# A change to a kernel

A Trainium2 kernel in Tile for eight cores. Each change is traced through the code before it is run; then its result is given, and at the end why.

## The inputs

From the reference program:

~~~python
D_MODEL = 1024
BATCH = 1
SEQ = 1024
DEPTH = 1
N_META = 16
CHUNK = 64
HG_HEADS = 4
HG_DK = 128
HG_DV = 128
GDN_HEADS = 4
GDN_DK = 128
GDN_DV = 128
CONV_W = 4
HG_WIDTH = HG_HEADS * HG_DK
GDN_WIDTH = GDN_HEADS * GDN_DV
D_MIX = HG_WIDTH + GDN_WIDTH
IN_COLS = 4 * HG_WIDTH + 4 * GDN_WIDTH + 2 * GDN_HEADS
EPS = 1e-6
kernel_name = "hymba_hgrn2_gated_deltanet_layer"
_drawn_inputs = setup_float32
def setup_float32(seed: int = 0) -> dict:
    key = jax.random.key(0)
    ks = jax.random.split(key, 14)
    f32 = jnp.float32
    x = jax.random.normal(ks[0], (BATCH, SEQ, D_MODEL), f32)
    meta_tokens = jax.random.normal(ks[1], (N_META, D_MODEL), f32)
    norm_w = 1.0 + 0.02 * jax.random.normal(ks[2], (DEPTH, D_MODEL), f32)
    w_in = jax.random.normal(ks[3], (DEPTH, D_MODEL, IN_COLS), f32) * D_MODEL ** -0.5
    conv_w = jax.random.normal(ks[4], (DEPTH, CONV_W, 3 * GDN_WIDTH), f32) * CONV_W ** -0.5
    hg_lb_logits = 0.5 * jax.random.normal(ks[5], (DEPTH + 1, HG_WIDTH), f32)
    hg_norm_w = 1.0 + 0.02 * jax.random.normal(ks[6], (DEPTH, HG_DV), f32)
    gdn_A_log = jnp.log(jax.random.uniform(ks[7], (DEPTH, GDN_HEADS), f32, 1.0, 16.0))
    dt = jnp.exp(jax.random.uniform(ks[8], (DEPTH, GDN_HEADS), f32, jnp.log(0.001), jnp.log(0.1)))
    gdn_dt_bias = dt + jnp.log(-jnp.expm1(-dt))
    gdn_norm_w = 1.0 + 0.02 * jax.random.normal(ks[9], (DEPTH, GDN_DV), f32)
    w_out = jax.random.normal(ks[10], (DEPTH, D_MIX, D_MODEL), f32) * D_MIX ** -0.5
    final_norm_w = 1.0 + 0.02 * jax.random.normal(ks[11], (D_MODEL,), f32)
    return {"x": x, "meta_tokens": meta_tokens, "norm_w": norm_w, "w_in": w_in, "conv_w": conv_w,
            "hg_lb_logits": hg_lb_logits, "hg_norm_w": hg_norm_w, "gdn_A_log": gdn_A_log,
            "gdn_dt_bias": gdn_dt_bias, "gdn_norm_w": gdn_norm_w, "w_out": w_out,
            "final_norm_w": final_norm_w}
def setup_float32(seed=0):
    import zlib
    import numpy as np
    out = dict(_drawn_inputs(seed))
    spreads = {}
    factors = {'norm_w': 3.43, 'hg_norm_w': 7.387, 'gdn_norm_w': 7.229, 'final_norm_w': 2.829}
    for name, (base, spread) in spreads.items():
        noise = np.random.default_rng([zlib.crc32(name.encode()), seed]).standard_normal(out[name].shape)
        drawn = base * np.exp(spread * noise) if base else spread * noise
        out[name] = __import__('jax').numpy.asarray(drawn.astype(out[name].dtype))
    for name, factor in factors.items():
        out[name] = (out[name] * factor).astype(out[name].dtype)
    return out
def setup_inputs():
    return {k: jnp.asarray(v).astype(jnp.bfloat16) for k, v in setup_float32(0).items()}
~~~

## The kernel

This version passes the check below. Parts that the changes do not touch are left out, as marked.

~~~python
import numpy as np
from concourse import mybir, bass
from concourse.libnrt import PhysicalAddress, get_dma_mask_from_physical, logical_to_physical_core_id
ACT = mybir.ActivationFunctionType
ALU = mybir.AluOpType
BF = mybir.dt.bfloat16
F32 = mybir.dt.float32
U16 = mybir.dt.uint16
NEG = -30000.0
SET_SILU = "silu_and_others"
SET_LNEXP = "natural_log_exp_and_others"
SET_EXP = "exp_and_others"
T = 528
NT = 264
EPS = 1e-6
def input_shard_spec():
    return {}
def _rank_target(arm, rank):
    l = arm.logical
    t = logical_to_physical_core_id(l - l % 8 + rank, arm.node_id_4)
    pa = PhysicalAddress.from_phys(t, node_id=arm.node_id_4)
    return pa.pnc, pa.rid, get_dma_mask_from_physical(arm.pa.phys, t)
# ... lines 23 to 55 left out
def kernel(tc, ins, outs):
    with tc.manual_schedule():
        _kernel(tc, ins, outs)
def _kernel(tc, ins, outs):
    nc = tc.nc
    out = outs[0]
    V, S, G, PE, SP = nc.vector, nc.scalar, nc.gpsimd, nc.tensor, nc.sync
# ... lines 63 to 67 left out
    with ExitStack() as es:
# ... lines 69 to 72 left out
        def sb(name, shape, dt=BF):
            return P1.tile(shape, dt, name=name)
        def psb(name):
            return psP.tile([128, 512], F32, name=name, tag="b")
        def ps(name, shape=(128, 512), dt=F32):
            return psM.tile(list(shape), dt, name=name, tag="m")
        cw = cb_np.shape[1]
        CB = sb("CB", [128, cw])
        CF = sb("CF", [128, 24], F32)
        def C(k):
            o, n = off[k]
            return CB[:, o:o + n]
        ident = C("ident")
# ... lines 86 to 96 left out
        wvab = sb("wvab", [128, 8, 130])
        n0 = off["sel"][0] + 16
        S.dma_start(out=CB[:, 0:n0], in_=cb_d[:, 0:n0])
        S.dma_start(out=xp[16:32, :], in_=x[0, 496:512, :])
# ... lines 101 to 108 left out
        def load_w(name, base, t=None):
            if t is None:
                t = sb("w_" + name, [128, 8, 128])
            wraw[name] = t
            SP.dma_start(out=t[:, :, 0:128], in_=w_in[0, :, bass.ds(j128 + base, 128)].rearrange("(k p) c -> p k c", p=128))
        def load_x(i):
            SP.dma_start(out=xt[i][:], in_=x[0, bass.ds(half * 512 + 128 * i, 128), :])
# ... lines 116 to 123 left out
        SP.dma_start(out=prm[57:58, :], in_=ins["gdn_norm_w"][:, :])
        load_w("gq", 2048)
        load_w("gv", 3072)
        SP.dma_start(out=wab8[:], in_=w_in[0, :, 4096:4104].rearrange("(k p) c -> p k c", p=128))
        load_w("v", 1024, wvab)
        SP.dma_start(out=ald[:, 0, :], in_=ins["gdn_A_log"][0:1, :].to_broadcast([128, 4]))
        SP.dma_start(out=ald[:, 1, :], in_=ins["gdn_dt_bias"][0:1, :].to_broadcast([128, 4]))
# ... lines 131 to 143 left out
        raw = {}
        for nm in ("gk", "gq", "gv"):
            raw[nm] = sb("raw_" + nm, [128, 3 + T])
            G.memset(raw[nm][:, 0:3], 0.0)
# ... lines 148 to 152 left out
        AT = sb("AT", [128, 4, 128])
        gout = sb("gout", [128, 7, 1024])
        LV = (1, 2, 4, 8, 16, 32, 64)
# ... lines 156 to 163 left out
        def eps_rsqrt(o, ssq, n, parts):
            t = P2.tile([128, 1], F32, name="rs_t", tag="rs_t")
            S.activation(t[0:parts], ssq, ACT.Ln, scale=1.0 / n, bias=epst[0:parts])
            S.activation(o, t[0:parts], ACT.Exp, scale=-0.5)
        dg = {}
        for nm in ("gk", "gq", "gv"):
            for tap in range(4):
                dg[nm, tap] = sb("dg_%s%d" % (nm, tap), [128, 128])
        def conv_diag(nm, eng):
            g = {"gq": 0, "gk": 1, "gv": 2}[nm]
            for tap in range(4):
                c = 3 * tap + g
                eng.tensor_scalar(dg[nm, tap][:], ident, cvw[:, c:c + 1], 1.0, op0=ALU.mult, op1=ALU.mult)
        uT = sb("uT", [128, 8, T])
        scrA = sb("scrA", [128, 1024])
        ssq = sb("ssq", [128, 5], F32)
        rs = sb("rs", [128, 5], F32)
        rsb = sb("rsb", [128, 2, 5])
        rst = sb("rst", [128, 5], F32)
        RB = sb("RB", [128, T], F32)
        selm = sb("selm", [32, 16])
        rbp = {}
        uts = {}
        def x_sq(i):
            xx, n = (xp, 32) if i == 0 else (xt[i - 1], 128)
            S.activation(scrA[0:n], xx[:], ACT.Square, accum_out=ssq[0:n, i:i + 1])
        def x_rs(a, b):
            t = P2.tile([128, 5], F32, name="rs_x", tag="rs_x")
            S.activation(t[:, a:b], ssq[:, a:b], ACT.Ln, scale=1.0 / 1024, bias=epst[:])
            S.activation(rs[:, a:b], t[:, a:b], ACT.Exp, scale=-0.5)
        def x_split(a, b):
            V.tensor_copy(rsb[:, 0, a:b], rs[:, a:b])
            V.tensor_tensor(rsb[:, 1, a:b], rs[:, a:b], rsb[:, 0, a:b], op=ALU.subtract)
        def x_rb(h):
            p = rbp[h] = ps("rb%d" % h)
            parts = [(0, 0, 32, selm[:]), (16, 1, 128, ident), (144, 2, 128, ident[:, 0:120])] if h == 0 else \
                [(0, 2, 128, ident[:, 120:128]), (8, 3, 128, ident), (136, 4, 128, ident)]
            for o, c, k, r in parts:
                n = r.shape[-1]
                for i in range(2):
                    PE.matmul(p[:, o:o + n], lhsT=rsb[0:k, i, c:c + 1].to_broadcast([k, 128]), rhs=r, start=(i == 0), stop=(i == 1), skip_group_check=True)
            if h == 0:
                for i in range(2):
                    PE.matmul(p[0:16, 300:301], lhsT=selm[:], rhs=rsb[0:32, i, 0:1], start=(i == 0), stop=(i == 1), skip_group_check=True)
        def x_rbc(h):
            S.copy(RB[:, h * NT:(h + 1) * NT], rbp[h][:, 0:NT])
            if h == 0:
                S.copy(rst[0:16, 4:5], rbp[0][0:16, 300:301])
        def x_tr(i):
            if i < 4:
                pt = ps("pt%d" % i, (128, 8, 128), BF)
                for k in range(8):
                    PE.transpose(pt[:, k, :], xt[i][:, k * 128:(k + 1) * 128], ident)
            else:
                pt = ps("ptp", (128, 8, 16), F32)
                for k in range(8):
                    PE.matmul(pt[:, k, :], lhsT=xp[0:32, k * 128:(k + 1) * 128], rhs=selm[:], start=True, stop=True)
            uts[i] = pt
        def x_ev(i):
            o, n = (16 + 128 * i, 128) if i < 4 else (0, 16)
            V.tensor_tensor(uT[:, :, o:o + n], uts[i][:], nwb[:].unsqueeze(2).to_broadcast([128, 8, n]), op=ALU.mult)
        def proj_half(w, p, h):
            for k in range(8):
                PE.matmul(p, lhsT=w[:, k, 0:128], rhs=uT[:, k, h * NT:(h + 1) * NT], start=(k == 0), stop=(k == 7))
        pjs = {}
        def proj_raw_pe(nm, h):
            pjs[nm, h] = ps("pj_%s%d" % (nm, h), (128, NT))
            proj_half(wraw[nm], pjs[nm, h][:], h)
        def raw_evac(nm, h):
            V.tensor_tensor(raw[nm][:, 3 + h * NT:3 + (h + 1) * NT], pjs[nm, h][:], RB[:, h * NT:(h + 1) * NT], op=ALU.mult)
        def proj_raw(nm, h):
            proj_raw_pe(nm, h)
            raw_evac(nm, h)
        cvT = {nm: sb(nm + "T", [128, T]) for nm in ("gk", "gq", "gv")}
        def conv_half(nm, h):
            pcv = ps("cv_%s%d" % (nm, h), (128, NT))
            for tap in range(4):
                PE.matmul(pcv[:], lhsT=dg[nm, tap][:], rhs=raw[nm][:, h * NT + tap:h * NT + tap + NT], start=(tap == 0), stop=(tap == 3))
            S.activation(cvT[nm][:, h * NT:(h + 1) * NT], pcv[:], ACT.Silu)
        cq = sb("cq", [128, T], F32)
        def conv_v(h, taps=range(4), E=None):
            E = E or V
            o = cq[:, h * NT:(h + 1) * NT]
            for tap in taps:
                i = raw["gq"][:, h * NT + tap:h * NT + tap + NT]
                w = cvw[:, 3 * tap:3 * tap + 1]
                if tap == 0:
                    E.tensor_scalar(o, i, w, 1.0, op0=ALU.mult, op1=ALU.mult)
                else:
                    E.scalar_tensor_tensor(o, i, w, o, op0=ALU.mult, op1=ALU.add)
        def silu_q(h):
            S.activation(cvT["gq"][:, h * NT:(h + 1) * NT], cq[:, h * NT:(h + 1) * NT], ACT.Silu)
        def warm(n):
            pw_ = ps("pwarm")
            for _ in range(n):
                PE.matmul(pw_[:], lhsT=wz[:, 0:128], rhs=wz[:], start=True, stop=True)
        G.memset(ssq[:], 1.0)
        G.memset(gout[:], 0.0)
        for b in LV:
            G.memset(Zt[b][:], 0.0)
        G.memset(AT[:], 0.0)
        vh = sb("vh", [128, 5, 128])
        Am = sb("Am", [128, 5, 128])
        kdB = sb("kdB", [128, 5, 128])
        ukv = sb("ukv", [128, 5, 256])
        uw = sb("uw", [128, 5, 256])
        KinT = sb("KinT", [128, 5, 128])
        ZX = {b: sb("ZX%d" % b, [128, 128]) for b in (1, 2, 4, 8)}
        WXs = sb("WXs", [128, 2, 128])
        def dummy(t, n, w=512):
            for _ in range(n):
                PE.matmul(t[:, 0:w], lhsT=wz[:, 0:128], rhs=wz[:, 0:w], start=True, stop=True)
        x_sq(0)
        x_sq(1)
        x_sq(2)
        x_rs(0, 3)
        x_sq(3)
        x_sq(4)
        x_rs(3, 5)
        warm(6)
        pn = ps("pn", (128, 8), BF)
        PE.transpose(pn[:], prn[:], ident[0:8, 0:8])
        V.tensor_copy(nwb[:], pn[:])
        V.tensor_copy(mcol[:].unsqueeze(2), CF[0:32, 0:24].rearrange("p (a r) -> p a r", a=3)[:, 1:2, bass.ds(vp, 1)])
        V.tensor_scalar(selm[:], C("sel")[0:32, :], mcol[:], None, op0=ALU.mult)
        x_tr(0)
        x_tr(4)
        x_tr(1)
        x_ev(0)
        x_ev(4)
        x_ev(1)
        x_tr(2)
        x_split(0, 3)
        x_ev(2)
        proj_raw_pe("gk", 0)
        pp = psb("pp")[:, 0:29].bitcast(BF)
        PE.transpose(pp, prm[:], ident[0:58, 0:58])
        x_tr(3)
        V.tensor_copy(pc[:], pp)
        V.tensor_copy(cvw[:].unsqueeze(2), pc[:, 0:48].rearrange("p (a h) -> p a h", h=4)[:, :, bass.ds(jv, 1)])
        conv_diag("gk", G)
        conv_diag("gq", G)
        for t in (vh, Am, kdB, ukv, uw, KinT):
            G.memset(t[:, 4, :], 0.0)
        for b in (1, 2, 4, 8):
            G.memset(ZX[b][:], 0.0)
        G.memset(WXs[:], 0.0)
        x_ev(3)
        x_rb(0)
        x_rbc(0)
        S.preload_act_table_set(SET_SILU)
        x_split(3, 5)
        V.tensor_copy(rst[:, 0:4], rs[:, 1:5])
        raw_evac("gk", 0)
        proj_raw("gq", 0)
        for g in range(2):
            V.tensor_copy(wvab[:, :, 128 + g:129 + g], wab8[:, :, bass.ds(jv + 4 * g, 1)])
        conv_v(0, (0, 1))
        x_rb(1)
        x_rbc(1)
        proj_raw("gq", 1)
        conv_v(0, (2, 3))
        silu_q(0)
        conv_half("gk", 0)
        proj_raw("gk", 1)
        pvt = [psb("pv0"), psb("pv1")]
        def pv_mm(c):
            o, n = chunks[c]
            bnk, col = (c // 2, 130 * (c % 2)) if c < 4 else (0, 260)
            for k in range(8):
                PE.matmul(pvt[bnk][:, col:col + 130], lhsT=uT[:, k, o:o + 128], rhs=wvab[:, k, :], start=(k == 0), stop=(k == 7))
        chunks = [(16 + 128 * c, 128) for c in range(4)] + [(0, 16)]
        conv_half("gq", 1)
        pv_mm(4)
        conv_half("gk", 1)
        V.tensor_copy(msel[:].unsqueeze(2), CF[:, 0:24].rearrange("p (a r) -> p a r", a=3)[:, :, bass.ds(vp, 1)])
        dtm = sb("dtm", [128, 2, 1], F32)
        V.memset(dtm[:], 0.0)
        V.tensor_copy(dtm[:, 0, :], ald[:, 1, bass.ds(jv, 1)])
        V.tensor_copy(lbd2[:].unsqueeze(2), pc[:, 48:56].rearrange("p (a h) -> p a h", h=4)[:, :, bass.ds(jv, 1)])
        lbt = sb("lbt", [128, 4], F32)
        V.tensor_tensor(lbt[:, 0:1], lbd2[:, 0:1], lbd2[:, 1:2], op=ALU.subtract)
        G.tensor_scalar(pc[:, 56:57], pc[:, 56:57], 0.25, 1.0, op0=ALU.mult, op1=ALU.mult)
        G.tensor_scalar(pc[:, 57:58], pc[:, 57:58], 0.5, 1.0, op0=ALU.mult, op1=ALU.mult)
        V.tensor_scalar(lbt[:, 0:1], lbt[:, 0:1], 43.0, -43.0, op0=ALU.min, op1=ALU.max)
        G.memset(smask[:], 1.0)
        G.memset(smask[:, 0:1], 0.0)
        G.memset(smask[:, 16:T].rearrange("p (c n) -> p c n", n=128)[:, :, 0:1], 0.0)
        conv_diag("gv", G)
        SP.dma_start(out=xr[0:64, :], in_=x[0, bass.ds(pid * 64, 64), :])
        SP.dma_start(out=xr[64:128, :], in_=x[0, bass.ds(pid * 64 + 512, 64), :])
        SP.dma_start(out=fnw[:], in_=ins["final_norm_w"][:].unsqueeze(0).to_broadcast([128, 1024]))
        kT, qT, vgT = cvT["gk"], cvT["gq"], cvT["gv"]
        sqk = sb("sqk", [128, T])
        sqq = sb("sqq", [128, T])
        V.tensor_tensor(sqk[:], kT[:], kT[:], op=ALU.mult)
        V.tensor_tensor(sqq[:], qT[:], qT[:], op=ALU.mult)
        S.preload_act_table_set(SET_LNEXP)
        qh = sb("qh", [128, T])
        kf = sb("kf", [128, T], F32)
        kh = sb("kh", [128, T])
        fE = sb("fE", [128, T], F32)
        for c in range(4):
            pv_mm(c)
        pst = ps("pst")
        for c, (o, n) in enumerate(chunks):
            PE.matmul(pst[:, c:c + 1], lhsT=sqk[:, o:o + 128], rhs=C("ones")[:, 0:1], start=True, stop=True)
            PE.matmul(pst[:, 5 + c:6 + c], lhsT=sqq[:, o:o + 128], rhs=C("ones")[:, 0:1], start=True, stop=True)
        PE.matmul(pst[:, 16:32], lhsT=kT[:, 0:128], rhs=kT[:, 0:16], start=True, stop=True)
        aexp = sb("aexp", [128, 4], F32)
        e1 = sb("e1", [128, 2, 5], F32)
# ... lines 375 to 380 left out
        YI = [[psb("Y00"), psb("Y01")], None]
        def act1(o, i, fn, **k3):
            def go():
                S.activation(o, i, fn, **k3)
            return go
        hold = {}
        def f_k():
            S.activation(kf[:], fE[:], ACT.Exp, scale=-1.0, bias=lbt[:, 3:4])
            def post():
                V.tensor_scalar(kf[:, 0:16], kf[:, 0:16], m128, None, op0=ALU.mult)
                G.tensor_copy(kh[:], kf[:])
            return [post]
        f_e = act1(fE[:], fE[:], ACT.Exp)
        f_l = act1(fE[:], fE[:], ACT.Ln, bias=1.0)
        def conv_gv(h):
            pcv = ps("cv_gv%d" % h, (128, NT))
            for tap in range(4):
                PE.matmul(pcv[:], lhsT=dg["gv", tap][:], rhs=raw["gv"][:, h * NT + tap:h * NT + tap + NT], start=(tap == 0), stop=(tap == 3))
            hold["cv", h] = pcv
            return None
        def gv_t(h):
            def go():
                o = gvE[:, h * NT:(h + 1) * NT]
                S.activation(o, hold["cv", h][:], ACT.Tanh, scale=0.5)
                return [lambda: V.scalar_tensor_tensor(vgT[:, h * NT:(h + 1) * NT], o, 1.0, hold["cv", h][:], op0=ALU.add, op1=ALU.mult)]
            return go
        def proj_unit(nm, h):
            p = ps("pj_%s%d" % (nm, h), (128, NT))
            proj_half(wraw[nm], p[:], h)
            return p
        for c in range(2):
            PE.matmul(YI[0][0][:, 128 * c:128 * c + 128], lhsT=kT[:, chunks[c][0]:chunks[c][0] + 128], rhs=kT[:, chunks[c][0]:chunks[c][0] + 128], start=True, stop=True)
        pf0 = proj_unit("f", 0)
        pf1 = ps("pj_f1", (128, NT))
        for k in range(4):
            PE.matmul(pf1[:], lhsT=wraw["f"][:, k, 0:128], rhs=uT[:, k, NT:T], start=(k == 0), stop=False)
        pvm = [p[:, 0:260].rearrange("p (c n) -> p c n", n=130) for p in pvt]
        for c in range(5):
            n = chunks[c][1]
            src = pvm[c // 2][:, c % 2, 128:130] if c < 4 else pvt[0][0:16, 388:390]
            V.scalar_tensor_tensor(adt[0:n, :, c:c + 1].rearrange("p a c -> p (a c)"), src, rst[0:n, c:c + 1], dtm[0:n, :, 0], op0=ALU.mult, op1=ALU.add)
        nab = sb("nab", [128, 2, 5], F32)
        V.scalar_tensor_tensor(nab[:], adt[:], -1.0, adt[:], op0=ALU.mult, op1=ALU.min)
        S.activation(e1[:], nab[:], ACT.Exp)
        naex = sb("naex", [128, 5], F32)
        V.tensor_scalar(naex[:], aexp[:, bass.ds(jv, 1)].to_broadcast([128, 5]), -1.0, None, op0=ALU.mult)
        V.tensor_scalar(naex[:, 4:5], naex[:, 4:5], m16, None, op0=ALU.mult)
        S.activation(l1[:], e1[:], ACT.Ln, bias=1.0)
        V.tensor_scalar(st[:, 0:4], pst[:, 0:4], EPS, None, op0=ALU.add)
        V.tensor_scalar(st[0:16, 4:5], pst[0:16, 4:5], EPS, None, op0=ALU.add)
        V.tensor_scalar(st[:, 5:9], pst[:, 5:9], EPS, 128.0, op0=ALU.add, op1=ALU.mult)
        V.tensor_scalar(st[0:16, 9:10], pst[0:16, 9:10], EPS, 128.0, op0=ALU.add, op1=ALU.mult)
        S.activation(lnr[:], st[:], ACT.Ln)
        for c in (4, 0, 1, 2, 3):
            if c < 4:
                S.activation(vh[:, c, :], pvm[c // 2][:, c % 2, 0:128], ACT.Copy, scale=rst[:, c:c + 1])
            else:
                S.activation(vh[0:16, 4, :], pvt[0][0:16, 260:388], ACT.Copy, scale=rst[0:16, 4:5])
        gz = sb("gz", [128, 5], F32)
        gzs = sb("gzs", [128, 2, 5])
        V.scalar_tensor_tensor(gz[:], adt[:, 0, :], 0.0, l1[:, 0, :], op0=ALU.max, op1=ALU.add)
        V.tensor_tensor(gz[:], gz[:], naex[:], op=ALU.mult)
        V.tensor_copy(gzs[:, 0, :], gz[:])
        V.tensor_tensor(gzs[:, 1, :], gz[:], gzs[:, 0, :], op=ALU.subtract)
        V.tensor_tensor(fE[:, 0:NT], pf0[:], RB[:, 0:NT], op=ALU.mult)
        exin = sb("exin", [128, 6, 5], F32)
        lnb = exin[:, 3, :]
        bst = exin[:, 1, :]
        wsk = exin[:, 4, :]
        wtq = exin[:, 5, :]
        V.scalar_tensor_tensor(lnb, adt[:, 1, :], 0.0, l1[:, 1, :], op0=ALU.min, op1=ALU.subtract)
        V.scalar_tensor_tensor(bst, lnr[:, 0:5], -0.5, lnb, op0=ALU.mult, op1=ALU.add)
        V.tensor_scalar(lbt[:, 3:4], lbt[:, 2:3], -1.0, None, op0=ALU.mult)
        for i in range(2):
            PE.matmul(pst[:, 32:37], lhsT=C("tri"), rhs=gzs[:, i, :], start=(i == 0), stop=(i == 1))
        for i in range(2):
            PE.matmul(pst[:, 37:42], lhsT=C("ones"), rhs=gzs[:, i, :], start=(i == 0), stop=(i == 1))
        for k in range(4, 8):
            PE.matmul(pf1[:], lhsT=wraw["f"][:, k, 0:128], rhs=uT[:, k, NT:T], start=False, stop=(k == 7))
        YI[1] = [psb("Y10"), psb("Y11")]
        for c in range(2, 4):
            PE.matmul(YI[1][0][:, 128 * (c - 2):128 * (c - 2) + 128], lhsT=kT[:, chunks[c][0]:chunks[c][0] + 128], rhs=kT[:, chunks[c][0]:chunks[c][0] + 128], start=True, stop=True)
        pjs["gv", 0] = ps("pj_gv0", (128, NT))
        gam, gl = pst[:, 32:37], pst[:, 37:42]
        spl = sb("spl", [128, 2, 2, 5])
        V.scalar_tensor_tensor(wsk, lnr[:, 0:5], -0.5, gam, op0=ALU.mult, op1=ALU.subtract)
        V.scalar_tensor_tensor(wtq, lnr[:, 5:10], -0.5, gam, op0=ALU.mult, op1=ALU.add)
        V.tensor_copy(spl[:, 0], exin[:, 4:6, :])
        V.tensor_tensor(spl[:, 1], exin[:, 4:6, :], spl[:, 0], op=ALU.subtract)
        V.tensor_tensor(bst, bst, gam, op=ALU.add)
        V.tensor_tensor(fE[:, NT:T], pf1[:], RB[:, NT:T], op=ALU.mult)
        V.tensor_scalar(fE[:], fE[:], 43.0, None, op0=ALU.min)
        gvE = sb("gvE", [128, T], F32)
# ... lines 474 to 476 left out
        def YB(g, a):
            return {0: (0, 0), 128: (1, 0), 256: (1, 256), 384: (0, 256)}[a]
        def YW(c, a):
            b, o = YB(c // 2, a)
            o += 128 * (c % 2)
            return YI[c // 2][b][:, o:o + 128]
        def YG(g, a):
            b, o = YB(g, a)
            return YI[g][b][:, o:o + 256].rearrange("p (c n) -> p c n", n=128)
        def expo_r(p, r, c, start, stop):
            for i in range(2):
                PE.matmul(p, lhsT=spl[:, i, r, c:c + 1].to_broadcast([128, 128]), rhs=ident[:, 0:p.shape[-1]], start=start and i == 0, stop=stop and i == 1, skip_group_check=True)
        dec = sb("dec", [128, 5, 128], F32)
        kw = dict(start=False, stop=True, skip_group_check=True)
        for c in range(4):
            PE.matmul(YW(c, 256), lhsT=ident, rhs=ident, start=(c % 2 == 0), stop=True, skip_group_check=True)
            PE.matmul(YW(c, 384), lhsT=ident, rhs=C("nstrict"), start=False, stop=False, skip_group_check=True)
        for c in range(4):
            expo_r(YW(c, 384), 0, c, False, True)
# ... lines 496 to 503 left out
        WT = [P1.tile([128, 2, 128], BF, name="WT%d" % g) for g in range(2)]
        XT = [P1.tile([128, 2, 128], BF, name="XT%d" % g) for g in range(2)]
        def blk(t, b, odd):
            return t.rearrange("p c (m h n) -> p c m h n", h=2, n=b)[:, :, :, odd, :]
        def mkb(b, odd, m=2):
            v = C("inv%d" % b).rearrange("p (m h n) -> p m h n", h=2, n=b)[:, :, odd, :]
            return v.unsqueeze(1).to_broadcast([128, m, 64 // b, b])
        for g in range(2):
# ... lines 512 to 514 left out
            for i in range(2):
                c = a + i
                PE.matmul(YW(c, 128), lhsT=Am[:, c, :], rhs=ident, **kw)
            for i in range(2):
                c = a + i
                PE.matmul(YW(c, 0), lhsT=ident, rhs=Am[:, c, :], start=(i == 0), stop=True, skip_group_check=True)
            S.copy(WT[g][:], YG(g, 128))
            G.tensor_copy(XT[g][:], ident.unsqueeze(1).to_broadcast([128, 2, 128]))
        f_l()
        fk_post = f_k()[0]
        raw_evac("gv", 0)
        V.tensor_scalar(exo[:, 1::2, 4:5], exo[:, 1::2, 4:5], m16, None, op0=ALU.mult)
        def inv_evac(g, b):
            a = 2 * g
            cp = V.tensor_copy if (g, b) in () else S.copy
            if b > 1:
                V.tensor_tensor(blk(Zt[b][:, a:a + 2, :], b, 0), blk(YG(g, 0), b, 0), mkb(b, 0), op=ALU.mult)
                if b < 64:
                    cp(WT[g][:], YG(g, 128))
                cp(blk(XT[g][:], b // 2, 1), blk(YG(g, 256), b // 2, 1))
        def inv_mm(g, b):
            for i in range(2):
                c = 2 * g + i
                Z = Zt[b][:, c, :]
# ... lines 539 to 542 left out
            for i in range(2):
                c = 2 * g + i
                Z = Zt[b][:, c, :]
# ... lines 546 to 553 left out
        dec2 = sb("dec2", [128, 4, 128], F32)
        def bc(col, n, a, b):
            return col[0:n, a:b].unsqueeze(2).to_broadcast([n, b - a, 128])
        idg = sb("idg", [128, 4, 128])
        def f_pqk():
            hold["pqk"] = ps("pqk", (128, 4, 128))
            for c in range(4):
                o = chunks[c][0]
                PE.matmul(hold["pqk"][:, c, :], lhsT=kT[:, o:o + 128], rhs=qT[:, o:o + 128], start=True, stop=True)
            return [qkd_go]
        def qkd_go():
            V.tensor_tensor(qkd[:], hold["pqk"][:], dec2[:], op=ALU.mult)
        def f_pd2():
            p = hold["pd2"] = ps("pd2", (128, 4, 128))
            for c in range(4):
                expo_r(p[:, c, :], 1, c, c == 0, False)
            return [lambda: S.activation(eq[:], p[:], ACT.Exp)]
        def f_pd2m():
            p = hold["pd2"]
            for c in range(4):
                for i in range(2):
                    PE.matmul(p[:, c, :], lhsT=ident, rhs=spl[:, i, 0, c:c + 1].to_broadcast([128, 128]), start=False, stop=False, skip_group_check=True)
                PE.matmul(p[:, c, :], lhsT=ident, rhs=C("nincl"), **kw)
            def post():
                S.activation(dec2[:], p[:], ACT.Exp)
                G.tensor_tensor(qg[:], eq[:], qT[:, 16:T].rearrange("p (c n) -> p c n", n=128), op=ALU.mult)
            return [post]
        def f_pkk():
            p = ps("pkk", (128, 4, 128), BF)
            for c in range(4):
                PE.transpose(p[:, c, :], kT[:, chunks[c][0]:chunks[c][0] + 128], ident)
            return [lambda: V.tensor_tensor(ukv[:, 0:4, 128:256], p[:], bc(ckb, 128, 0, 4), op=ALU.mult),
                    lambda: V.tensor_tensor(kdB[:, 0:4, :], p[:], bc(ckd, 128, 0, 4), op=ALU.mult)]
        def f_pkv():
            p = ps("pkv", (128, 4, 128), BF)
            for c in range(4):
                PE.transpose(p[:, c, :], vgT[:, chunks[c][0]:chunks[c][0] + 128], ident)
            return [lambda: V.tensor_tensor(ukv[:, 0:4, 0:128], p[:], bc(beta, 128, 0, 4), op=ALU.mult)]
        def px_a():
            p = hold["px"] = pst[:, 128:512]
            expo_r(p[:, 48:64], 0, 4, True, False)
            PE.matmul(p[:, 48:64], lhsT=ident, rhs=C("nstrict")[:, 0:16], **kw)
            def post():
                S.activation(dec[0:16, 4, 0:16], p[0:16, 48:64], ACT.Exp, bias=exin[0:16, 1, 4:5])
            def post2():
                V.tensor_tensor(Am[0:16, 4, 0:16], pst[0:16, 16:32], dec[0:16, 4, 0:16], op=ALU.mult)
                V.tensor_tensor(ZX[1][0:16, 0:16], Am[0:16, 4, 0:16], C("inv1")[0:16, 0:16], op=ALU.mult)
            return [post, post2]
        def px_b():
            p = hold["px"]
            PE.matmul(p[:, 16:32], lhsT=Am[:, 4, :], rhs=ident[:, 0:16], start=True, stop=True, skip_group_check=True)
            PE.matmul(p[:, 0:16], lhsT=ident, rhs=Am[:, 4, 0:16], **kw)
            PE.matmul(p[:, 32:48], lhsT=ident, rhs=ident[:, 0:16], **kw)
            return [wxs_go]
        def wxs_go():
            V.tensor_copy(WXs[0:16, :, 0:16], pst[0:16, 144:176].rearrange("p (a n) -> p a n", a=2))
        def px_level(b):
            def go():
                p = hold["px"]
                if b < 8:
                    PE.matmul(p[:, 0:16], lhsT=WXs[:, 0, :], rhs=ZX[b][:, 0:16], **kw)
                PE.matmul(p[:, 16:48], lhsT=ZX[b][:], rhs=WXs[:, :, 0:16], **kw)
                def post():
                    if b < 8:
                        V.tensor_tensor(ZX[2 * b][0:16, 0:16], p[0:16, 0:16], C("inv%d" % (2 * b))[0:16, 0:16], op=ALU.mult)
                    wxs_go()
                return [post]
            return go
        def px_t():
            PE.matmul(pst[:, 256:384], lhsT=kT[:, 0:128], rhs=ident, **kw)
            PE.matmul(pst[:, 384:512], lhsT=vgT[:, 0:128], rhs=ident, **kw)
            def post():
                V.tensor_tensor(kdB[0:16, 4, :], pst[0:16, 256:384], ckd[0:16, 4:5].to_broadcast([16, 128]), op=ALU.mult)
                V.tensor_tensor(ukv[0:16, 4, 0:128], pst[0:16, 384:512], beta[0:16, 4:5].to_broadcast([16, 128]), op=ALU.mult)
            return [post]
        def px_u():
            p = hold["px"]
            PE.matmul(p[:, 128:256], lhsT=WXs[:, 1, :], rhs=ukv[:, 4, 0:128], start=True, stop=True)
            return [lambda: S.copy(uw[0:16, 4, 0:128], p[0:16, 128:256])]
        Gc = sb("Gc", [128, T], F32)
        Gm = Gc[:, 16:T]
        Eiq = sb("Eiq", [128, 512])
        Qin = sb("Qin", [128, 512])
        Dk = sb("Dk", [128, T], F32)
        Eik = sb("Eik", [128, T])
        Kin = sb("Kin", [128, T])
        Dl = {b: sb("Dl%d" % b, [128, 512], F32) for b in (64, 32, 16)}
        El = {b: sb("El%d" % b, [128, 512]) for b in (64, 32, 16)}
        X = {b: sb("X%d" % b, [128, 512]) for b in (64, 32, 16)}
        Dd = sb("Dd", [128, 512], F32)
        Edq = sb("Edq", [128, 512])
        Edk = sb("Edk", [128, 512])
        Qd = sb("Qd", [128, 512])
        Kd = sb("Kd", [128, 512])
        cdec = sb("cdec", [128, 4], F32)
        cc = sb("cc", [128, 4], F32)
        def vw(t, b):
            return t.rearrange("p (c n) -> p c n", n=b)
        def hb(t, b):
            return t.rearrange("p (c h n) -> p c h n", h=2, n=b)
        def hg_scan():
            V.tensor_tensor_scan(Gc[:, 0:272], smask[:, 0:272], lf[:, 0:272], 0.0, op0=ALU.mult, op1=ALU.add)
        def hg_scan2():
            V.tensor_tensor_scan(Gc[:, 272:T], smask[:, 272:T], lf[:, 272:T], 0.0, op0=ALU.mult, op1=ALU.add)
            G.tensor_tensor(vw(Dk[:, 16:T], 128), vw(Gm, 128)[:, :, 127:128].to_broadcast([128, 4, 128]), vw(Gm, 128), op=ALU.subtract)
            G.tensor_tensor(Dk[:, 0:16], Gc[:, 15:16].to_broadcast([128, 16]), Gc[:, 0:16], op=ALU.subtract)
        def hg_d():
            for b in (64, 32, 16):
                g4, d4 = hb(Gm, b), hb(Dl[b][:], b)
                ref = g4[:, :, 0, b - 1:b].to_broadcast([128, 512 // (2 * b), b])
                G.tensor_tensor(d4[:, :, 0, :], ref, g4[:, :, 0, :], op=ALU.subtract)
                G.tensor_tensor(d4[:, :, 1, :], g4[:, :, 1, :], ref, op=ALU.subtract)
            G.tensor_tensor(vw(Dd[:], 16), vw(Gm, 16), vw(Gm, 16)[:, :, 7:8].to_broadcast([128, 32, 16]), op=ALU.subtract)
        def hg_dd():
            V.tensor_scalar(Dd[:], Dd[:], 60.0, -60.0, op0=ALU.min, op1=ALU.max)
        def hg_eiq():
            S.activation(Eiq[:], Gm, ACT.Exp)
        def hg_eik():
            S.activation(Eik[:], Dk[:], ACT.Exp)
            return [lambda: G.tensor_tensor(Kin[:], Eik[:], kh[:], op=ALU.mult)]
        def hg_dq():
            S.activation(Edq[:], Dd[:], ACT.Exp)
            return [lambda: G.tensor_tensor(Qd[:], Edq[:], qh[:, 16:T], op=ALU.mult)]
        def hg_dk():
            S.activation(Edk[:], Dd[:], ACT.Exp, scale=-1.0)
            return [lambda: G.tensor_tensor(Kd[:], Edk[:], kh[:, 16:T], op=ALU.mult)]
        def hg_x(b, h, eng):
            x4, e4 = hb(X[b][:], b), hb(El[b][:], b)
            eng.tensor_tensor(x4[:, :, h, :], e4[:, :, h, :], hb((kh if h == 0 else qh)[:, 16:T], b)[:, :, h, :], op=ALU.mult)
        def hg_kt():
            pkt = ps("pkt", (128, 5, 128), BF)
            for c, (o, n) in enumerate(chunks):
                PE.transpose(pkt[:, c, :], Kin[:, o:o + 128], ident)
            def post():
                S.copy(KinT[:, 0:4, :], pkt[:, 0:4, :])
                S.copy(KinT[0:16, 4, :], pkt[0:16, 4, :])
            return [post]
        def idg_go():
            S.activation(cdec[:], vw(Gm, 128)[:, :, 127:128].rearrange("p c n -> p (c n)"), ACT.Exp)
            G.tensor_copy(cc[:, 1:2], cdec[:, 0:1])
            G.tensor_tensor(cc[:, 2:3], cc[:, 1:2], cdec[:, 1:2], op=ALU.mult)
            G.tensor_tensor(cc[:, 3:4], cc[:, 2:3], cdec[:, 2:3], op=ALU.mult)
        zs = {nm: sb(nm + "_s", [128, T]) for nm in ("zg", "zh", "q")}
        def half_unit(nm, h, part, eng):
            def go():
                if part == 0:
                    hold[nm, h] = (psb("pj_%s%d" % (nm, h))[:, 0:256] if nm == "zh" or (nm == "zg" and h == 1) else ps("pj_%s%d" % (nm, h), (128, 256)))
                p, w = hold[nm, h], wraw[nm]
                for k in range(4 * part, 4 * part + 4):
                    PE.matmul(p[:], lhsT=w[:, k, 0:128], rhs=uT[:, k, 16 + h * 256:272 + h * 256], start=(k == 0), stop=(k == 7))
                if part == 1:
                    dst = zs[nm][:, 16 + h * 256:272 + h * 256]
                    def post():
                        V.tensor_tensor(dst, p[:], RB[:, 16 + h * 256:272 + h * 256], op=ALU.mult)
                    return [post]
            return go
        zE = {"q": fE, "zg": sb("zgE", [128, T], F32), "zh": sb("zhE", [128, T], F32)}
        zsg = {nm: sb(nm + "S", [128, 512]) for nm in ("zg", "zh")}
        def z_t(nm):
            def go():
                a = 16
                S.activation(zE[nm][:, a:T], zs[nm][:, a:T], ACT.Tanh, scale=0.5)
                o = qh[:, 16:T] if nm == "q" else zsg[nm][:]
                return [lambda: V.scalar_tensor_tensor(o, zE[nm][:, a:T], 1.0, zs[nm][:, a:T], op0=ALU.add, op1=ALU.mult)]
            return go
        sched = {}
        def slot(k, fs):
            for f in fs:
                d = 2
                if isinstance(f, tuple):
                    f, d = f
                for i, r in enumerate(f() or ()):
                    sched.setdefault(k + d + i, []).append(r)
        def run_pend(k):
            for r in sched.pop(k, ()):
                r()
        stsend = sb("stsend", [128, 2, 128])
        SHf = sb("SHf", [128, 4, 128], F32)
        SHb = sb("SHb", [128, 4, 128])
        def hu(nm, h, part):
            return half_unit(nm, h, part, V)
        def hg_r():
            hold["pR"] = ps("pR", (128, 4, 128))
            PE.matmul(pst[:, 384:512], lhsT=KinT[:, 4, :], rhs=vh[:, 4, :], start=True, stop=True)
            for c in range(4):
                PE.matmul(hold["pR"][:, c, :], lhsT=KinT[:, c, :], rhs=vh[:, c, :], start=True, stop=True)
            def post():
                S.copy(SHf[:, 0, :], pst[:, 384:512])
                S.copy(SHb[:, 0, :], SHf[:, 0, :])
                hg_s(0)
            return [post]
        def hg_s(c):
            dst = SHf[:, c + 1, :] if c < 3 else stsend[:, 0, :]
            V.scalar_tensor_tensor(dst, SHf[:, c, :], cdec[:, c:c + 1], hold["pR"][:, c, :], op0=ALU.mult, op1=ALU.add)
            if c < 3:
                S.copy(SHb[:, c + 1, :], SHf[:, c + 1, :])
        def gvh(part):
            def go():
                if part == 0:
                    pjs["gv", 1] = ps("pj_gv1", (128, NT))
                for k in range(4 * part, 4 * part + 4):
                    PE.matmul(pjs["gv", 1][:], lhsT=wraw["gv"][:, k, 0:128], rhs=uT[:, k, NT:T], start=(k == 0), stop=(k == 7))
                if part == 1:
                    return [lambda: raw_evac("gv", 1)]
            return go
        QH = sb("QH", [128, 512])
        def go_load():
            S.preload_act_table_set(SET_EXP)
        def qin_go():
            G.tensor_tensor(Qin[:], Eiq[:], qh[:, 16:T], op=ALU.mult)
            hg_x(64, 1, G)
            hg_x(32, 1, G)
        def qh_go():
            for c in (1, 2, 3):
                S.activation(QH[:, 128 * c:128 * c + 128], Qin[:, 128 * c:128 * c + 128], ACT.Copy, scale=cc[:, c:c + 1])
        def el(b):
            return act1(El[b][:], Dl[b][:], ACT.Exp)
        def idg2(a):
            def go():
                for c in (a, a + 1):
                    V.tensor_scalar(idg[:, c, :], ident, egl[:, c:c + 1], None, op0=ALU.mult)
            return go
        def lf_go():
            S.activation(lf[:], kf[:], ACT.Ln, scale=-(1.0 - 1e-7), bias=1.0)
        Q = [
            [lambda: conv_gv(0), (px_a, 2), fk_post, gvh(0)], [lf_go, gvh(1), hg_scan],
            [hu("q", 0, 0), go_load, hg_scan2], [hu("q", 0, 1), (gv_t(0), 1), lambda: [hg_d]],
            [lambda: conv_gv(1), (px_b, 1), idg2(0)], [hu("q", 1, 0), (px_t, 1), (px_level(1), 1), el(64)],
            [(f_pkk, 1), (gv_t(1), 1), hg_eiq], [hu("q", 1, 1), (px_level(2), 1), (hg_eik, 1)],
            [(f_pd2, 1), (px_level(4), 1)], [(f_pkv, 1), (px_level(8), 1), idg2(2), hg_dd],
            [(f_pd2m, 1), (z_t("q"), 2), el(32), lambda: [hg_x0]], [hu("zg", 0, 0)],
            [(f_pqk, 1), idg_go, lambda: [qin_go]], [],
        ]
        def hg_x0():
            hg_x(64, 0, G)
            hg_x(32, 0, G)
        def xt_final(g):
            S.copy(blk(XT[g][:], 64, 1), blk(YG(g, 256), 64, 1))
        rounds = [(g, b) for b in LV for g in range(2)]
        inv_evac(*rounds[0])
        for k_, (g, b) in enumerate(rounds):
            if k_ < 13:
                inv_evac(*rounds[k_ + 1])
            inv_mm(g, b)
            if k_ == 13:
                xt_final(0)
                xt_final(1)
            run_pend(k_)
            slot(k_, Q[k_])
        PT = sb("PT", [128, 4, 128])
        Qe = sb("Qe", [128, 4, 128])
        PP1 = sb("PP1", [128, 128])
        SG = sb("SG", [128, 4, 128])
        puws = []
        for g in range(2):
            puw = psb("puw%d" % g)[:].rearrange("p (i n) -> p i n", i=2)
            puws.append(puw)
# ... lines 811 to 815 left out
        def pt_go(a):
            V.tensor_tensor(PT[:, a:a + 2, :], idg[:, a:a + 2, :], pwt[:, 128 * a:128 * a + 256].rearrange("p (i n) -> p i n", n=128), op=ALU.subtract)
        def pt_pe(a):
            for i in (a, a + 1):
                PE.matmul(pwt[:, 128 * i:128 * i + 128], lhsT=uw[:, i, 128:256], rhs=kdB[:, i, :], start=True, stop=True)
        px_u_post = px_u()
        zg0_post = hu("zg", 0, 1)()[0]
        V.tensor_copy(uw[:, 0:2, 128:256], puws[0][:, :, 128:256])
        S.copy(uw[:, 2:4, 128:256], puws[1][:, :, 128:256])
# ... lines 825 to 828 left out
        pt_pe(2)
        PE.matmul(pst[:, 256:384], lhsT=kdB[:, 4, :], rhs=uw[:, 4, 0:128], start=True, stop=True)
        hu("zg", 1, 0)()
        V.tensor_copy(uw[:, 0:2, 0:128], puws[0][:, :, 0:128])
        S.copy(uw[:, 2:4, 0:128], puws[1][:, :, 0:128])
        kt_post()
        pt_go(0)
        V.tensor_copy(SG[:, 0, :], pst[:, 256:384])
        pt_go(2)
        zg0_post()
        el(16)()
        PPs = {1: PP1}
        def qe(a):
            V.tensor_tensor(Qe[:, a:a + 2, :], qg[:, a:a + 2, :], pwq[:, 128 * a:128 * a + 256].rearrange("p (i n) -> p i n", n=128), op=ALU.subtract)
        def qe_pe(a):
            for i in range(2):
                PE.matmul(pwq[:, 128 * (a + i):128 * (a + i) + 128], lhsT=uw[:, a + i, 128:256], rhs=qkd[:, a + i, :], start=True, stop=True)
        for c in range(4):
# ... lines 847 to 854 left out
            if c == 1:
                zg1_post = hu("zg", 1, 1)()[0]
            if c == 2:
                hu("zh", 0, 0)()
            if c == 3:
                zh0_post = hu("zh", 0, 1)()[0]
            V.tensor_copy(SG[:, c + 1, :] if c < 3 else stsend[:, 1, :], pcc[:, 0, :])
            if c == 0:
                hg_r_post[0]()
# ... lines 864 to 876 left out
        stall = sb("stall", [128, 8, 256])
        with tc.collective(replica_groups=group8, shared_outs=[stall[:]], sems=1) as col:
            (recv,) = col.sems
            inc = col.remote_dma_broadcast_einops(stall[:], stsend[:].rearrange("p a b -> p (a b)"), remote_sem=recv, repeat="R p f -> S p R f")
            col.wait_inc(recv, inc, acquire=[stall[:]])
        im1 = sb("im1", [128, 1], F32)
        V.tensor_scalar(im1[:], m128, -1.0, 1.0, op0=ALU.mult, op1=ALU.add)
        pwq = psb("pwq")
        def pp_go(c):
            pps = ps("pps%d" % c)
            PPs[c + 1] = sb("PP%d" % (c + 1), [128, 128])
            PE.matmul(pps[:, 0:128], lhsT=PT[:, c, :], rhs=PPs[c][:], start=True, stop=True)
            S.copy(PPs[c + 1][:], pps[:, 0:128])
        qe_pe(0)
        qe_pe(2)
        pp_go(1)
        hu("zh", 1, 0)()
        pp_go(2)
        zh1_post = hu("zh", 1, 1)()[0]
        zg_post = z_t("zg")()
        hg_x(16, 0, V)
# ... lines 898 to 903 left out
        QQ = sb("QQ", [128, 4, 128])
# ... lines 905 to 926 left out
        for c in range(4):
            sl = slice(128 * c, 128 * c + 128)
            PE.matmul(pog[:, sl], lhsT=uw[:, c, 0:128], rhs=qkd[:, c, :], start=(c == 0), stop=False, skip_group_check=True)
            PE.matmul(pog[:, sl], lhsT=SG[:, c, :], rhs=Qe[:, c, :], **kw)
        for c in range(4):
            sl = slice(128 * c, 128 * c + 128)
            PE.matmul(poh[:, sl], lhsT=SHb[:, c, :], rhs=Qin[:, sl], start=(c == 0), stop=False, skip_group_check=True)
            PE.matmul(poh[:, sl], lhsT=vh[:, c, :], rhs=AT[:, c, :], **kw)
        zh_post[0]()
        for c in range(4):
            sl = slice(128 * c, 128 * c + 128)
            PE.matmul(poh[:, sl], lhsT=Sin[:, 0:128], rhs=(QH if c else Qin)[:, sl], **kw)
        for c in range(4):
            sl = slice(128 * c, 128 * c + 128)
            PE.matmul(pog[:, sl], lhsT=Sin[:, 128:256], rhs=(QQ if c else Qe)[:, c, :], **kw)
        ysend = xt[3][:].rearrange("p (h n) -> p h n", h=2)
        yall = sb("yall", [128, 2, 8, 64])
# ... lines 944 to 950 left out
        def t_go(hh):
            V.scalar_tensor_tensor(t1s[hh][:], po[hh][:], pc[:, 56 + hh:57 + hh], (zh, zg)[hh][:], op0=ALU.mult, op1=ALU.mult)
        def sq_go(hh):
            S.activation(sqs[hh][:], po[hh][:], ACT.Square)
# ... lines 955 to 969 left out
        with tc.collective(replica_groups=group8, shared_outs=[yall[:, 0], yall[:, 1]], sems=2) as col:
            incs = [col.remote_dma_broadcast_einops(yall[:, hh], ysend[:, hh, :].rearrange("p (s f) -> p s f", s=8), remote_sem=col.sems[hh], rearrange="R p S f -> S p R f") for hh in (1, 0)]
            for hh in (1, 0):
                col.wait_inc(col.sems[hh], incs[hh], acquire=[yall[:, hh]])
        dummy(pout[0], 2)
        for n in range(2):
# ... lines 976 to 995 left out
        NP = 4
        W = 1024 // NP
# ... lines 998 to 1003 left out
        with tc.collective(replica_groups=group8, shared_outs=[gout[:]], sems=NP) as col:
            for arm in tc.SwitchCoreId([mybir.EngineType.Pool], n=512):
# ... lines 1006 to 1011 left out
                if r == 0:
                    col.wait_entry_barrier(synchronizes=[gout[:]])
                    for n in range(NP):
                        col.wait_inc(col.sems[n], 80, acquire=[gout[:, :, W * n:W * n + W]])
        for h in range(2):
            S.dma_start(out=out[0, 512 * h:512 * h + 64, :], in_=yo[64 * h:64 * h + 64, :])
# ... lines 1018 to 1022 left out
~~~

## The check

Each version is built for the chip and then run in the instruction-level simulator with its race detector on. The run must end, and the outputs must be finite and agree with the reference within bounds. A version can fail by a data race, a semaphore race, a deadlock, NaN or inf, wrong values, a read of memory that it has not written, or a refusal by the build. The simulator fills memory that was never written with NaN and refuses most reads of bytes that still belong to an earlier tile. Tile gives a tile its slot at its first write; tiles of one tag take their slots in the order in which the code first writes them, while other ready work may be reordered; a deadlock over slots is found when the kernel is built.

## Change 1, to the kernel above

~~~diff
--- before.py
+++ after.py
@@ -270,6 +270,7 @@
         KinT = sb("KinT", [128, 5, 128])
         ZX = {b: sb("ZX%d" % b, [128, 128]) for b in (1, 2, 4, 8)}
         WXs = sb("WXs", [128, 2, 128])
+        vpx = sb("vpx", [128, 128])
         def dummy(t, n, w=512):
             for _ in range(n):
                 PE.matmul(t[:, 0:w], lhsT=wz[:, 0:128], rhs=wz[:, 0:w], start=True, stop=True)
@@ -308,6 +309,7 @@
         for b in (1, 2, 4, 8):
             G.memset(ZX[b][:], 0.0)
         G.memset(WXs[:], 0.0)
+        G.memset(vpx[:], 0.0)
         x_ev(3)
         x_rb(0)
         x_rbc(0)
@@ -329,11 +331,16 @@
         pvt = [psb("pv0"), psb("pv1")]
         def pv_mm(c):
             o, n = chunks[c]
-            bnk, col = (c // 2, 130 * (c % 2)) if c < 4 else (0, 260)
+            if c == 4:
+                for k in range(8):
+                    PE.matmul(pvt[0][:, 260:276], lhsT=wvab[:, k, 0:128], rhs=uT[:, k, 0:16], start=(k == 0), stop=(k == 7))
+                for k in range(8):
+                    PE.matmul(pvt[0][:, 276:278], lhsT=uT[:, k, 0:128], rhs=wvab[:, k, 128:130], start=(k == 0), stop=(k == 7))
+                return
+            bnk, col = c // 2, 130 * (c % 2)
             for k in range(8):
                 PE.matmul(pvt[bnk][:, col:col + 130], lhsT=uT[:, k, o:o + 128], rhs=wvab[:, k, :], start=(k == 0), stop=(k == 7))
         chunks = [(16 + 128 * c, 128) for c in range(4)] + [(0, 16)]
-        conv_half("gq", 1)
         pv_mm(4)
         conv_half("gk", 1)
         V.tensor_copy(msel[:].unsqueeze(2), CF[:, 0:24].rearrange("p (a r) -> p a r", a=3)[:, :, bass.ds(vp, 1)])
@@ -415,9 +422,10 @@
         for k in range(4):
             PE.matmul(pf1[:], lhsT=wraw["f"][:, k, 0:128], rhs=uT[:, k, NT:T], start=(k == 0), stop=False)
         pvm = [p[:, 0:260].rearrange("p (c n) -> p c n", n=130) for p in pvt]
-        for c in range(5):
+        V.tensor_tensor(vpx[:, 0:16], pvt[0][:, 260:276], RB[:, 0:16], op=ALU.mult)
+        for c in (4, 0, 1, 2, 3):
             n = chunks[c][1]
-            src = pvm[c // 2][:, c % 2, 128:130] if c < 4 else pvt[0][0:16, 388:390]
+            src = pvm[c // 2][:, c % 2, 128:130] if c < 4 else pvt[0][0:16, 276:278]
             V.scalar_tensor_tensor(adt[0:n, :, c:c + 1].rearrange("p a c -> p (a c)"), src, rst[0:n, c:c + 1], dtm[0:n, :, 0], op0=ALU.mult, op1=ALU.add)
         nab = sb("nab", [128, 2, 5], F32)
         V.scalar_tensor_tensor(nab[:], adt[:], -1.0, adt[:], op0=ALU.mult, op1=ALU.min)
@@ -431,11 +439,8 @@
         V.tensor_scalar(st[:, 5:9], pst[:, 5:9], EPS, 128.0, op0=ALU.add, op1=ALU.mult)
         V.tensor_scalar(st[0:16, 9:10], pst[0:16, 9:10], EPS, 128.0, op0=ALU.add, op1=ALU.mult)
         S.activation(lnr[:], st[:], ACT.Ln)
-        for c in (4, 0, 1, 2, 3):
-            if c < 4:
-                S.activation(vh[:, c, :], pvm[c // 2][:, c % 2, 0:128], ACT.Copy, scale=rst[:, c:c + 1])
-            else:
-                S.activation(vh[0:16, 4, :], pvt[0][0:16, 260:388], ACT.Copy, scale=rst[0:16, 4:5])
+        for c in range(4):
+            S.activation(vh[:, c, :], pvm[c // 2][:, c % 2, 0:128], ACT.Copy, scale=rst[:, c:c + 1])
         gz = sb("gz", [128, 5], F32)
         gzs = sb("gzs", [128, 2, 5])
         V.scalar_tensor_tensor(gz[:], adt[:, 0, :], 0.0, l1[:, 0, :], op0=ALU.max, op1=ALU.add)
@@ -626,6 +631,9 @@
                 V.tensor_tensor(kdB[0:16, 4, :], pst[0:16, 256:384], ckd[0:16, 4:5].to_broadcast([16, 128]), op=ALU.mult)
                 V.tensor_tensor(ukv[0:16, 4, 0:128], pst[0:16, 384:512], beta[0:16, 4:5].to_broadcast([16, 128]), op=ALU.mult)
             return [post]
+        def px_v():
+            PE.matmul(pst[:, 0:128], lhsT=vpx[:], rhs=ident, start=True, stop=True, skip_group_check=True)
+            return [lambda: V.tensor_copy(vh[0:16, 4, :], pst[0:16, 0:128])]
         def px_u():
             p = hold["px"]
             PE.matmul(p[:, 128:256], lhsT=WXs[:, 1, :], rhs=ukv[:, 4, 0:128], start=True, stop=True)
@@ -777,7 +785,7 @@
             S.activation(lf[:], kf[:], ACT.Ln, scale=-(1.0 - 1e-7), bias=1.0)
         Q = [
             [lambda: conv_gv(0), (px_a, 2), fk_post, gvh(0)], [lf_go, gvh(1), hg_scan],
-            [hu("q", 0, 0), go_load, hg_scan2], [hu("q", 0, 1), (gv_t(0), 1), lambda: [hg_d]],
+            [hu("q", 0, 0), go_load, hg_scan2], [hu("q", 0, 1), px_v, (gv_t(0), 1), lambda: [hg_d]],
             [lambda: conv_gv(1), (px_b, 1), idg2(0)], [hu("q", 1, 0), (px_t, 1), (px_level(1), 1), el(64)],
             [(f_pkk, 1), (gv_t(1), 1), hg_eiq], [hu("q", 1, 1), (px_level(2), 1), (hg_eik, 1)],
             [(f_pd2, 1), (px_level(4), 1)], [(f_pkv, 1), (px_level(8), 1), idg2(2), hg_dd],
~~~

### Trace

**Step 1. The hunks in order.**
- Hunk 1: new SBUF tile `vpx` [128, 128] in BF, 256 bytes per partition, from `P1`.
- Hunk 2: `G.memset(vpx[:], 0.0)` on the gpsimd queue.
- Hunk 3: `pv_mm(4)` becomes two eight-step groups in `pvt[0]`, columns 260:276 and 276:278. The line `conv_half("gq", 1)` disappears, and with it one `psM` tile of tag "m", four matmuls and a Silu.
- Hunk 4: a vector multiply fills `vpx[:, 0:16]`; the `adt` loop order becomes 4, 0, 1, 2, 3; the chunk 4 source becomes `pvt[0][0:16, 276:278]`.
- Hunk 5: the scalar copy into `vh[0:16, 4, :]` goes; chunks 0 to 3 stay.
- Hunk 6: `px_v`, a matmul into `pst[:, 0:128]` and a copy into `vh[0:16, 4, :]`.
- Hunk 7: `px_v` is put in `Q[3]` with default delay 2.

**Step 2. `vpx`: who writes it?** The memset covers all 128 columns. Later `V.tensor_tensor(vpx[:, 0:16], pvt[0][:, 260:276], RB[:, 0:16], op=ALU.mult)` overwrites 16 of them. One input is PSUM and the other SBUF, which VectorE allows, and the output is SBUF. `RB[:, 0:16]` comes from `x_rbc(0)`, which writes columns 0:264. The memset touches SBUF only, legal for gpsimd. Every byte read by `px_v` is therefore written.

**Step 3. The new `pv_mm(4)`.** First group: `lhsT=wvab[:, k, 0:128]`, `rhs=uT[:, k, 0:16]`, so the output is [128, 16], value channel by meta token. k = 0 starts, k = 3 adds, k = 7 stops. Second group: `lhsT=uT[:, k, 0:128]`, `rhs=wvab[:, k, 128:130]`, output [128, 2]; rows 0:16 are the meta tokens.

Does the second `start` spoil the first group? The Trainium skill's PSUM page says a first matmul clears bits over the bank and leaves the data. The first group is already complete at k = 7, so nothing further accumulates there. `pv_mm(0)` and `pv_mm(1)` later use columns 0:260 of that bank and keep 260:278. `wvab[:, :, 128:130]` is filled by the `for g in range(2)` copies before. This closes.

**Step 4. The chunk 4 gates.** `src` is `pvt[0][0:16, 276:278]`, [16, 2], matching `adt[0:16, :, 4:5]` flattened to two columns and `dtm[0:16, :, 0]`. The scale `rst[0:16, 4:5]` is written in `x_rbc(0)`. The changed loop order makes no difference, because each trip has its own column of `adt`.

**Step 5. The removed convolution.** What did `conv_half("gq", 1)` supply? Its body ends in `S.activation(cvT[nm][:, h * NT:(h + 1) * NT], pcv[:], ACT.Silu)`. With nm = "gq" and h = 1 that writes `cvT["gq"][:, 264:528]`.

Other writers of `cvT["gq"]` are sought. `silu_q(0)` writes `cvT["gq"][:, 0:264]` from `cq[:, 0:264]`. `conv_v(0, (0, 1))` and `conv_v(0, (2, 3))` fill only that half of `cq`. No `conv_v(1)` and no `silu_q(1)` is called. `conv_half("gk", 0)` and `conv_half("gk", 1)` write `cvT["gk"]`. `proj_raw("gq", 1)` still fills `raw["gq"]`, but that is the convolution's input, not its result. There is no memset of `cvT`.

Could a left-out line write it before its first use? `cvT` is created after the left-out block at 156 to 163, and everything from there through the first read is printed. The next left-out block, 375 to 380, follows that read.

**Step 6. The first reader.** `kT, qT, vgT = cvT["gk"], cvT["gq"], cvT["gv"]` only names the tile. Then `V.tensor_tensor(sqq[:], qT[:], qT[:], op=ALU.mult)` reads all 528 columns. Columns 0:264 were written by `silu_q(0)`; columns 264:528 have no writer. The tile does have a slot, given by the first half's write, so the build need not object, and no wait can repair it because there is no producer to wait for.

The read meets bytes never written, filled with NaN. If the run continued, chunk 2 (columns 272:400) and chunk 3 (400:528) would carry NaN into `pst[:, 7:9]`, and chunk 1 (144:272) into `pst[:, 6:7]`; `lnr`, `f_pqk` and `qg` would follow. The read comes ahead of those consequences.

**Step 7. `px_v` against the other users of `pst`.** Does the matmul overwrite something still needed? `px_a` at trip 0 has delay 2: `post` runs at trip 2 and `post2` at trip 3. `post2` reads `pst[0:16, 16:32]`. At trip 3 `run_pend(3)` comes before `slot(3, Q[3])`, so `post2` is written ahead of `px_v`; a tracked write-after-read dependence orders the two. The stats at 0:10 were read for `st`, and the printed readers of `gam` at 32:37 are earlier. Line blocks 474 to 476 and 496 to 503 are left out, so other readers of `gl` are not visible.

Does `start=True` damage an open group? `px_a` has ended. `px_b` runs at trip 4 with its own `start=True`, and levels 1, 2, 4 and 8 follow that. `px_t` at trip 5 with `start=False` finds 256:512 with bits cleared by `px_b`. The `px_v` data survive the clear in `px_b`.

**Step 8. The transposed value.** `lhsT=vpx[:]` with `rhs=ident` gives out[t, d] = vpx[d, t], the wanted [16, 128] in rows 0:16. The copy is set for trip 3 + 2 = 5, ahead of `hg_r`, which uses `vh[:, 4, :]` as a matmul operand and whose call is in left-out lines after the rounds. Rows 16:128 of `vh[:, 4, :]` keep the zero memset. The move of the prefix values closes.

**Step 9. The other neighbours.** Dropping one tag "m" tile removes a link from that chain without adding a holder. Growth of 256 bytes needs no sum.

**Step 10. Forecast.** The meta-token value path holds together. The fault is the deleted line: half of `cvT["gq"]` loses its only writer, and `sqq` reads it on every schedule. It should first show as a read of never-written SBUF, with NaN in the outputs as the closely related second appearance.

Verdict before the run: it reads memory that it has not written, or goes out of bounds (chance of passing: 3 in 100).

### Result

The version read memory that it had not written, or went out of bounds.

~~~text
concourse.bass_interp.WorkerFailure: Worker process crashed during simulation: 1 (exit code 1), 2 (exit code 1), 3 (exit code 1), 4 (exit code 1), 5 (exit code 1), 6 (exit code 1), 7 (exit code 1), 8 (exit code 1)
Worker 1 raised RuntimeError: Attempt to read data for sbuf tensor gqT_217 (id: 70) accessed memory that's partially uninitialized
(The other workers' errors are in this exception's `raised`, and on stderr.)
~~~

## Trying a fix

Steps 5 and 6 found this fault. The message's `gqT_217` is the tile `cvT["gq"]`, "partially uninitialized" because only columns 0:264 have a writer once `conv_half("gq", 1)` is deleted; all eight workers stop on it. A repair has to supply columns 264:528 before `sqq`, and the deleted call does so in its old place.

~~~diff
--- before.py
+++ after.py
@@ -342,4 +342,5 @@
                 PE.matmul(pvt[bnk][:, col:col + 130], lhsT=uT[:, k, o:o + 128], rhs=wvab[:, k, :], start=(k == 0), stop=(k == 7))
         chunks = [(16 + 128 * c, 128) for c in range(4)] + [(0, 16)]
+        conv_half("gq", 1)
         pv_mm(4)
         conv_half("gk", 1)
~~~

The restored call writes `cvT["gq"][:, 264:528]` from `raw["gq"]` and the `gq` diagonals, both already made, so `sqq` reads a full tile. The tag "m" order returns to that of the passing kernel. What remains is what the first fault hid: the split prefix projection, the gates at 276:278 and `px_v` writing `pst[:, 0:128]` amid the left-out readers of `gl`. Steps 3, 4 and 8 hold, so a pass is likely. Chance of passing: 85 in 100.

The patched version passed the check.

The run confirms that columns 264:528 now have a writer and that the moved prefix path passes with it; the patched version was not run on a chip. The patch cures the fault and gives up only the call's removal. `conv_v(1)` with `silu_q(1)` before `sqq` would also write those columns; it is untried. The try's "all eight workers stop on it" overreads: all eight crashed, but the printed error is worker 1's.

## Why change 1 failed

The deciding rule, that a version can fail by a read of memory that it has not written, comes from the check. Before the change, `conv_half("gq", 1)` stood ahead of the full-width read and filled the second half. No wait can replace a missing producer.

A chip would be harmed as well (not run): the second half of the query would be whatever SBUF held, and it enters `sqq`, `f_pqk` and `qg`, so the results would be wrong.

The trace in hindsight. The forecast was right. Steps 5 and 6 decided it, by listing the writers of `cvT["gq"]` and then finding the full-width read. Recounted: 264 + 264 = 528; chunk 1 spans 144:272 and so meets columns 264:272, and chunks 2 and 3 lie wholly in the unwritten half. Step 7 left open unseen readers of `pst` in left-out lines. The patched version keeps `px_v` and the new `pv_mm(4)`, so its pass settles those doubts for the simulator only.

To carry over. When a change deletes a call that fills part of a tile, list the remaining writers of that part by column range and compare them with every read that reaches it, beginning with the first.
